# A change to a kernel

A Trainium2 kernel in Tile. Each change is traced through the code before it is run; then its result is given, and at the end why.

## The inputs

From the reference program:

~~~python
D_MODEL = 1024
BATCH = 1
SEQ = 512
DEPTH = 1
DEC_BATCH = 1
DEC_SEQ = 512
PAST_LEN = 128
N_MEM = 256
EPS = 1e-6
S5_WIDTH = D_MODEL // 2
S5_GROUP = 16
S5_GROUPS = S5_WIDTH // S5_GROUP
S5_STATE = 64
DIFF_HEADS = 4
DIFF_DH = D_MODEL // 16
DIFF_VDH = 2 * DIFF_DH
DIFF_QK_WIDTH = 2 * DIFF_HEADS * DIFF_DH
DIFF_WIDTH = DIFF_HEADS * DIFF_VDH
X_HEADS = 4
X_DH = D_MODEL // 8
X_WIDTH = X_HEADS * X_DH
BRANCH_WIDTH = D_MODEL // 2
N_BRANCH = 3
D_FF = -(-8 * D_MODEL // (3 * 256)) * 256
ROPE_THETA = 500000.0
ROPE_DIM = DIFF_DH // 4
Q_BLOCK = 128
IN_SPLITS = (S5_WIDTH,
             S5_WIDTH + DIFF_QK_WIDTH,
             S5_WIDTH + 2 * DIFF_QK_WIDTH,
             S5_WIDTH + 2 * DIFF_QK_WIDTH + DIFF_WIDTH,
             S5_WIDTH + 2 * DIFF_QK_WIDTH + DIFF_WIDTH + X_WIDTH)
IN_COLS = IN_SPLITS[-1] + N_BRANCH * D_MODEL
kernel_name = 'hybrid_s5_diffattn_memory_encoder'
~~~

The reference program's inputs, by name, type and shape:

~~~text
x_prompt: float32 [1, 512, 1024]
x_sample: float32 [1, 512, 1024]
mem_prompt: float32 [1, 256, 1024]
mem_sample: float32 [1, 256, 1024]
norm_mix: float32 [1, 1024]
norm_mem: float32 [1, 1024]
w_in: float32 [1, 1024, 5632]
s5_lambda_re: float32 [1, 2, 32, 64]
s5_lambda_im: float32 [1, 2, 32, 64]
s5_log_step: float32 [1, 2, 32]
s5_b_re: float32 [1, 2, 32, 64, 16]
s5_b_im: float32 [1, 2, 32, 64, 16]
s5_c_re: float32 [1, 2, 32, 16, 64]
s5_c_im: float32 [1, 2, 32, 16, 64]
s5_d: float32 [1, 512]
s5_w_glu: float32 [1, 512, 512]
s5_b_glu: float32 [1, 512]
diff_lambda_q1: float32 [1, 64]
diff_lambda_k1: float32 [1, 64]
diff_lambda_q2: float32 [1, 64]
diff_lambda_k2: float32 [1, 64]
diff_subln: float32 [1, 128]
w_mem_kv: float32 [1, 1024, 1024]
w_up: float32 [1, 3, 512, 1024]
w_out: float32 [1, 1024, 1024]
norm_ffn: float32 [1, 1024]
w_ffn_in: float32 [1, 1024, 5632]
w_ffn_out: float32 [1, 2816, 1024]
norm_final: float32 [1024]
~~~

## The kernel

This version passes the check below. Parts that the changes do not touch are left out, as marked.

~~~python
import math
from contextlib import ExitStack, contextmanager
import numpy as np
import concourse.bass as bass
import concourse.tile as tile
from concourse import mybir
from concourse._compat import with_exitstack
F32 = mybir.dt.float32
F32R = mybir.dt.float32r
I32 = mybir.dt.int32
AF = mybir.ActivationFunctionType
ALU = mybir.AluOpType
AX = mybir.AxisListType
PSUM = bass.MemoryType.PSUM
DRAM = bass.MemoryType.DRAM
P = 128
L = 512
DM = 1024
KD = DM // P
NS = 2
NT = NS * L
EPS = 1e-6
NMEM = 256
FF = 2816
KFF = FF // P
T = 8
NC = L // T
G = 32
VISITS = ((0, 0, 2), (1, 0, 3), (2, 0, 3), (3, 0, 4), (0, 2, 5), (1, 3, 6), (2, 3, 6), (3, 4, 7), (0, 5, 9), (1, 6, 9),
          (2, 6, 9), (3, 7, 9))
NPAIR = 9
NPREP = (16, 28)
NG = (7, 6, 3)
NWARM = 10
SCAN = (33, 40, 47, 53, 60)
ROUND = 12582912.0
# ... lines 37 to 39 left out
    def __init__(self, tc, eng):
        self.tc, self.eng, self.on = tc, eng, False
    def put(self, ins):
        if self.on:
            self.tc.keep_in_program_order(ins)
        return ins
    def matmul(self, *args, **kw):
        return self.put(self.eng.matmul(*args, **kw))
    def transpose(self, *args, **kw):
        return self.put(self.eng.transpose(*args, **kw))
@with_exitstack
def encoder(ctx: ExitStack, tc: tile.TileContext, a, out):
    nc = tc.nc
    V, S, PO, PE = nc.vector, nc.scalar, nc.gpsimd, InOrder(tc, nc.tensor)
    cst = ctx.enter_context(tc.tile_pool(name="cst", bufs=1))
    edge = ctx.enter_context(tc.tile_pool(name="edge", bufs=1, side="right"))
    pad_r = edge.tile([P, 248], F32, name="pad_r")
    V.memset(pad_r, 0.0)
    wp = ctx.enter_context(tc.tile_pool(name="wp", bufs=2))
    rp = ctx.enter_context(tc.tile_pool(name="rp", bufs=2))
    V.memset(rp.tile([P, 184], F32, name="pad_c", bufs=1), 0.0)
    pools = {}
    def open_tags(es, side=None, **tags):
        for tag, n in tags.items():
            pools[tag] = es.enter_context(tc.tile_pool(name=tag, bufs=n, side=side, reuse_waits="tile"))
    def open_banks(**tags):
        bank_es.close()
        for tag, n in tags.items():
            pools[tag] = bank_es.enter_context(tc.tile_pool(name=tag, bufs=n, space=PSUM, reuse_waits="tile"))
# ... lines 69 to 72 left out
    drp = ctx.enter_context(tc.tile_pool(name="drp", bufs=1, space=DRAM))
    def slot(tag, shape=(P, NT), dt=F32, name="sl"):
        return pools[tag].tile(list(shape), dt, tag=tag, name=name)
    def bank(tag="mm"):
        return pools[tag].tile([P, 512], F32, tag=tag, name="bk" + tag)
    def aux():
        return bank("tr")
    ident = cst.tile([P, P], F32, name="ident")
    vec = cst.tile([P, N_VEC], F32, name="vec")
    nc.scalar.dma_start(vec, a["vecs"])
    onec = cst.tile([P, 2], F32, name="onec")
    V.memset(onec, 1.0)
    V.memset(cst.tile([P, 8], F32, name="pad_l"), 0.0)
    epsc = cst.tile([P, 1], F32, name="epsc")
    S.activation(out=epsc, in_=onec[:, 0:1], func=AF.Sqrt)
    S.activation(out=epsc, in_=onec[:, 0:1], func=AF.Copy, scale=EPS)
    def vcol(name, i=0):
        o = VEC[name][0] + i
        return vec[:, o : o + 1]
    def split(hi, lo, src, scale=None):
        if scale is None:
            h = S.copy(hi, src)
            l_ = V.tensor_tensor(out=lo, in0=src, in1=hi.bitcast(F32), op=ALU.subtract)
        else:
            h = S.activation(out=hi, in_=src, func=AF.Copy, scale=scale)
            l_ = V.scalar_tensor_tensor(out=lo, in0=src, scalar=scale, in1=hi.bitcast(F32), op0=ALU.mult, op1=ALU.subtract)
        return h, l_
    last_w = last_s = None
    def weight(src, n=DM, tag=None):
        nonlocal last_w, last_s
        wf = wp.tile([P, DM], F32, tag="wf", name="wf")
        last_w = nc.sync.dma_start(wf[:, :n], src)
        wh, wl = (slot(tag, dt=F32R, name=n_) if tag else wp.tile([P, DM], F32R, tag=n_, name=n_) for n_ in ("wh", "wl"))
        last_s = split(wh[:, :n], wl[:, :n], wf[:, :n])
        return wh, wl
    last_mm = None
    def mm3(outs, wh, wl, xs, k, nk):
        nonlocal last_mm
        ws = slice(k * P, (k + 1) * P)
        for s, (xh, xl) in enumerate(xs):
            PE.matmul(outs[s], wh[:, ws], xh, start=(k == 0), stop=False)
            PE.matmul(outs[s], wh[:, ws], xl, start=False, stop=False)
        for s, (xh, xl) in enumerate(xs):
            last_mm = PE.matmul(outs[s], wl[:, ws], xh, start=False, stop=(k == nk - 1))
    def proj(src, hi, lo, nk=KD, seqs=(0, 1)):
        wh, wl = weight(src, nk * P)
        outs = []
        for s in seqs:
            cs = slice(s * L, (s + 1) * L)
            outs.append(bank())
            for k in range(nk):
                mm3(outs[-1:], wh, wl, [(hi[k][:, cs], lo[k][:, cs])], k, nk)
        return outs
    def sum_sq(acc, x_, first, n=L, eng=PO):
        if first:
            S.square(acc[:, :n], x_)
        else:
            sq = rp.tile([P, L], F32, tag="nsq", name="nsq", bufs=2)
            S.square(sq[:, :n], x_)
            eng.tensor_tensor(out=acc[:, :n], in0=acc[:, :n], in1=sq[:, :n], op=ALU.add)
    def new_acc():
        return rp.tile([P, L], F32, tag="acc", name="acc", bufs=2)
    def rstd(acc, n, nt=4):
        ss = aux()
        for t in range(nt):
            PE.matmul(ss[:, t : t + 1], acc[:, t * P : (t + 1) * P], onec[:, 0:1], start=(t == 0), stop=(t == nt - 1))
        return factor(ss, n, nt)
    def factor(ss, n, nt=4, bias=epsc):
        rs = rp.tile([P, 4], F32, tag="rs", name="rs", bufs=4)
        S.activation(out=rs[:, :nt], in_=ss[:, :nt], func=AF.Sqrt, scale=1.0 / n, bias=bias)
        V.reciprocal(rs[:, :nt], rs[:, :nt])
        bc = aux()
        for t in range(nt):
            PE.transpose(bc[:, t * P : (t + 1) * P], rs[:, t : t + 1].broadcast_to([P, P]), ident)
        return rs, bc
    open_banks(mm=4, tr=4)
    bD = drp.tile([3, 4, P, NT], F32, name="bD")
    gD = drp.tile([24, P, NT], F32, name="gD")
    mD = drp.tile([4, P, 2, L], F32, name="mD")
    yD = drp.tile([512, T, NS, NC], F32, name="yD")
    uD = drp.tile([512, T, NS, NC], F32, name="uD")
# ... lines 154 to 161 left out
    def mem_part(i):
        mt_ = slot("ld", [P, 2, L], name="mt")
        for j in range(2):
            nc.sync.dma_start(mt_[:, j], a["memT"][:, 2 * i + j, :])
            split(mh[i][:, j, :], ml[i][:, j, :], mt_[:, j, :], scale=vcol("norm_mem", 2 * i + j))
    last_sq = None
    def sums(src, tag="wb", ss=None, ts=range(4)):
        nonlocal last_sq
        if ss is None:
            ss = rp.tile([P, 4], F32, tag="ss", name="ss", bufs=3)
        for t in ts:
            tk = slot(tag, [P, DM], name="tk")
            nc.sync.dma_start(tk, src[t])
            last_sq = S.activation(out=tk, in_=tk, func=AF.Square, accum_out=ss[:, t : t + 1])
        return ss
    xt = [slot("su", [P, KD, L], name="xt0"), [slot("wb", [P, 2, L], name="xt1") for _ in range(4)]]
    xt = [[xt[0][:, k] for k in range(KD)], [xt[1][k // 2][:, k % 2] for k in range(KD)], xt[0], xt[1]]
    def x_load(s, ts=range(4)):
        for i in ts:
            nc.sync.dma_start(xt[2][:, 2 * i : 2 * i + 2] if s == 0 else xt[3][i], a["xT"][s, :, 2 * i : 2 * i + 2, :])
    def x_norm(s, bc, ks):
        cs = slice(s * L, (s + 1) * L)
        for k in ks:
            x_ = xt[s][k]
            V.scalar_tensor_tensor(out=x_, in0=x_, scalar=vcol("norm_mix", k), in1=bc, op0=ALU.mult, op1=ALU.mult)
            S.copy(xh[k][:, cs], x_)
            V.tensor_tensor(out=xl[k][:, cs], in0=x_, in1=xh[k].bitcast(F32)[:, cs], op=ALU.subtract)
# ... lines 189 to 208 left out
    def mem_v(c, w):
        wh, wl = w
        if c == 0:
            ob.extend(bank() for _ in range(4))
        for im in [(i,) for i in range(4)] if c == 3 else [range(4)]:
            for n, (x_, w_) in enumerate(((mhk, wh), (mlk, wh), (mhk, wl))):
                for kt in (2 * c, 2 * c + 1):
                    wsl = slice((kt % 2) * L, (kt % 2) * L + L)
                    for i in im:
                        PE.matmul(ob[i], x_[kt][:, i * P : (i + 1) * P], w_[:, wsl], start=(kt == 0 and n == 0),
                                  stop=(kt == KD - 1 and n == 2))
    def queued():
        return tc.issue_after(last_w.ins)
    @contextmanager
    def yielding(sp):
        with tc.issue_after(sp[0].ins), tc.issue_after(sp[1].ins):
            yield
    idle = aux()
    for _ in range(NWARM):
        PE.matmul(idle[:, :P], pad_r[:, :P], pad_r[:, :P], start=True, stop=True)
    wf = wp.tile([P, DM], F32, tag="wf", name="wf")
    wh, wl = (wp.tile([P, DM], F32R, tag=n_, name=n_) for n_ in ("wh", "wl"))
# ... lines 231 to 269 left out
        _, bc = factor(ss1, DM)
# ... lines 271 to 295 left out
    def x_of(k, s):
        return xh[k][:, s * L : (s + 1) * L], xl[k][:, s * L : (s + 1) * L]
# ... lines 298 to 310 left out
    def behind():
        return tc.issue_after(last_mm.ins)
    def gates(n):
        for _ in range(n):
            t = next(todo)
            o = proj(a["w_in"][20 + t], xh, xl)
            gt = slot("ld", name="gt")
            for s in range(NS):
                cs = slice(s * L, (s + 1) * L)
                S.activation(out=gt[:, cs], in_=o[s], func=AF.Tanh, scale=0.5)
            nc.sync.dma_start(gD[t], gt)
    next(s5)
    gates(NG[0])
    next(s5)
    gates(NG[1] + 1 - len(SCAN))
    for i in range(len(SCAN)):
        if i:
            gates(1)
# ... lines 329 to 336 left out
    rpp = res_.enter_context(tc.tile_pool(name="rope", bufs=1, side="right", reuse_waits="tile"))
    rope = []
    for nm in ("c", "s"):
        r_ = rpp.tile([P, L], F32, tag=f"r{nm}", name=f"r{nm}")
# ... lines 341 to 344 left out
    wD = {(m, p): drp.tile([P, n, 2, P], F32, name=f"wD{m}_{p}") for m, p, n in pieces if n}
    def raw_in(raw, m, p, whole=True):
        f = slice(2 * p * P, (2 * p + 2) * P)
        nc.sync.dma_start(raw[:, 1:3], a["w_fo"][m, :, f].rearrange("p (a n) -> p a n", n=P))
        if whole:
            return nc.sync.dma_start(raw[:, 0::3], a["w_fo"][m + 4, :, f].rearrange("p (a n) -> p a n", n=P))
        f = slice((2 * p + 1) * P, (2 * p + 2) * P)
        return nc.sync.dma_start(raw[:, 3], a["w_fo"][m + 4, :, f])
    def raw_sums(raw):
        a21, a11, a12, a22 = (raw[:, i] for i in range(4))
        PO.tensor_tensor(out=a22, in0=a21, in1=a22, op=ALU.add)
        PO.tensor_tensor(out=a21, in0=a11, in1=a21, op=ALU.subtract)
        PO.tensor_tensor(out=a11, in0=a22, in1=a11, op=ALU.subtract)
        return PO.tensor_tensor(out=a12, in0=a12, in1=a11, op=ALU.subtract)
    def prepare(es_, todo_):
        pq = es_.enter_context(tc.tile_pool(name="pq", bufs=1, side="right", reuse_waits="tile"))
        raws = []
        def load():
            if len(raws) < len(todo_):
                raws.append(pq.tile([P, 4, P], F32, tag="raw", name="raw", bufs=4))
                with queued():
                    raw_in(raws[-1], *todo_[len(raws) - 1][:2])
        def part(n_, j, w_):
            m, p, _ = todo_[n_]
            k = w_.shape[1]
            hl = pq.tile([P, k, 2, P], F32R, tag=f"hl{k}", name="hl", bufs=k // 2)
            split(hl[:, :, 0], hl[:, :, 1], w_, scale=0.5)
            nc.sync.dma_start(wD[m, p][:, j : j + k], hl.bitcast(F32))
        for _ in range(3):
            load()
        yield
        for n_, (m, p, k) in enumerate(todo_):
            load()
            if k == 7:
                part(n_, 4, raws[n_][:, 1:4])
            if k == 7 or n_ == 0:
                raw_sums(raws[n_])
                yield
            part(n_, 0, raws[n_])
            if n_ + 1 < len(todo_) and todo_[n_ + 1][2] == 4:
                raw_sums(raws[n_ + 1])
            yield
    def half_piece(behind_=()):
        with ExitStack() as es_:
            for i_ in behind_:
                es_.enter_context(tc.issue_after(i_.ins))
            return next(prep, None)
# ... lines 392 to 395 left out
    for t in range(4):
# ... lines 397 to 402 left out
        V.tensor_tensor(out=ut, in0=ut, in1=yt, op=ALU.mult)
        S.activation(out=ut, in_=ut, func=AF.Tanh, scale=math.sqrt(2.0 / math.pi))
        V.scalar_tensor_tensor(out=yt, in0=ut, scalar=1.0, in1=yt, op0=ALU.add, op1=ALU.mult)
        for s in range(NS):
            split(*(z_[t][:, s * L : (s + 1) * L].rearrange("p (j c) -> p j c", j=T) for z_ in (zh, zl)), yt[:, :, s, :], scale=0.5)
        zs.append(yt)
    gates(NG[2])
    with behind():
        mrs = cst.tile([P, 4], F32, name="mrs")
# ... lines 412 to 415 left out
    bh = rp.tile([P, 4], F32, tag="bh", name="bh")
    V.tensor_scalar_mul(bh, vec[:, VEC["s5_b_glu"][0] : VEC["s5_b_glu"][0] + 4], 0.5)
    for t in range(4):
        o = proj(a["w_glu"][t], zh, zl, 4)
        sg = slot("zt", name="sg")
        for s in range(NS):
            S.activation(out=sg[:, s * L : (s + 1) * L], in_=o[s], func=AF.Tanh, scale=0.5, bias=bh[:, t : t + 1])
        for s in range(NS):
            g_ = sg[:, s * L : (s + 1) * L].rearrange("p (j c) -> p j c", j=T)
# ... lines 425 to 428 left out
    def softmax_parts(pool, col, sc, n, scale, nm, sums=None, bufs=2):
        nonlocal last_x
        nb = col.tile([P, 1], F32, tag=nm + "nb", name="nb")
        V.tensor_reduce(out=nb, in_=sc, axis=AX.X, op=ALU.max, negate=True)
        if scale != 1.0:
            V.tensor_scalar_mul(nb, nb, scale)
        e = pool.tile([P, n], F32, tag=nm + "e", name="e", bufs=bufs)
        sm = col.tile([P, 1], F32, tag=nm + "s", name="sm") if sums is None else sums
        last_x = S.activation(out=e, in_=sc, func=AF.Exp, bias=nb, scale=scale, accum_out=sm)
        if sums is not None:
            return e, sm
        r = col.tile([P, 1], F32, tag=nm + "r", name="r")
# ... lines 441 to 445 left out
    g04 = cst.tile([P, 1], F32, name="g04")
    V.tensor_scalar_mul(g04, vcol("diff_subln"), 0.5 * (1.0 - LAMBDA_INIT))
    mkh, mkl, mvh, mvl = [], [], [], []
    def memory(i):
# ... lines 450 to 452 left out
        if i < 2:
            V.tensor_tensor(out=mt_, in0=mt_, in1=mbc.unsqueeze(1).broadcast_to([P, 2, L]), op=ALU.mult)
            split(th, tl, mt_)
        else:
            for j in range(2):
                split(th[:, j], tl[:, j], mt_[:, j], scale=mrs[:, 2 * i - 4 + j : 2 * i - 3 + j])
        if i < 2:
            mkh.extend(th[:, j] for j in range(2))
# ... lines 461 to 466 left out
    open_banks(mm=2, sc=3, tr=2, oo=1)
    open_tags(phase, xT=1, xr=2)
    xa = phase.enter_context(tc.tile_pool(name="xa", bufs=2, reuse_waits="tile"))
    xcol = phase.enter_context(tc.tile_pool(name="xcol", bufs=2, reuse_waits="tile"))
    pes = ExitStack()
    prep = prepare(pes, pieces[: NPREP[0]])
    next(prep)
    queue = []
    owed = 0
    def fill(n):
        nonlocal owed
        owed += n
        while owed > 0 and queue:
            r = next(queue[0], None)
            if r is None:
                queue.pop(0)
            else:
                owed -= r
        if not queue:
            owed = 0
    def finish(g):
        while any(g is g_ for g_ in queue):
            fill(1)
    def units(src, hi, lo, use, nk=KD):
        wh, wl = weight(src, nk * P)
        for s in range(NS):
            cs = slice(s * L, (s + 1) * L)
            o = bank()
            for k in range(nk):
                mm3([o], wh, wl, [(hi[k][:, cs], lo[k][:, cs])], k, nk)
                if k == nk - 1:
                    use(s, o)
                if k % 2 == 1:
                    yield 6
    def gate_units():
        t = next(todo)
        gt = slot("ld", name="gt")
        def use(s, o):
            S.activation(out=gt[:, s * L : (s + 1) * L], in_=o, func=AF.Tanh, scale=0.5)
        yield from units(a["w_in"][20 + t], xh, xl, use)
        nc.sync.dma_start(gD[t], gt)
    def v_units(hf, res):
        ws = [weight(a["w_v"][hf, c]) for c in range(2)]
        for s in range(NS):
            vh, vl = (slot("v2" if hf == 1 and s == 0 else "v", [P, 4, 256], F32R, n_) for n_ in ("vh", "vl"))
            for i2 in range(2):
                ob = bank()
                for kt in range(KD):
                    wh, wl = ws[kt // 4]
                    wsl = slice(kt % 4 * 256, kt % 4 * 256 + 256)
                    for i in range(2):
                        dst = ob[:, i * 256 : i * 256 + 256]
                        tk = slice(s * L + (2 * i2 + i) * P, s * L + (2 * i2 + i + 1) * P)
                        PE.matmul(dst, xh[kt][:, tk], wh[:, wsl], start=(kt == 0 and i == 0), stop=False)
                        PE.matmul(dst, xh[kt][:, tk], wl[:, wsl], start=False, stop=False)
                        PE.matmul(dst, xl[kt][:, tk], wh[:, wsl], start=False, stop=(kt == KD - 1 and i == 1))
                    if kt == KD - 1:
                        split(*(v_[:, 2 * i2 : 2 * i2 + 2, :].rearrange("p t n -> p (t n)") for v_ in (vh, vl)), ob)
                    if kt % 2 == 1:
                        yield 6
            res.append((vh, vl))
    qs, qs_in = {}, []
    def xq_units(h):
        def use(s, o):
            qs[h, s] = tuple(xa.tile([P, L], F32R, tag=n_, name=n_, bufs=3) for n_ in ("qh", "ql"))
            qs_in[:] = split(*qs[h, s], o)
        return units(a["w_in"][16 + h], xh, xl, use)
    v0, v1, dq0 = [], [], {}
    for _ in xq_units(0):
# ... lines 536 to 539 left out
    lp = phase.enter_context(tc.tile_pool(name="lam", bufs=1, reuse_waits="tile"))
# ... lines 541 to 543 left out
    ld = lp.tile([P, 2], F32, tag="ld", name="ld", bufs=1)
    V.tensor_reduce(out=ld, in_=lv[:, 0:2, :], axis=AX.X, op=ALU.add)
    le = exp_small(nc, lp, ld, 2)
    nlam = cst.tile([P, 1], F32, name="nlam")
    V.tensor_scalar(out=nlam, in0=le[:, 1:2], scalar1=1.0, scalar2=-LAMBDA_INIT, op0=ALU.mult, op1=ALU.add)
    V.tensor_tensor(out=nlam, in0=nlam, in1=le[:, 0:1], op=ALU.subtract)
    xq = {h: xq_units(h) for h in range(1, 4)}
    queue += [xq[1], gate_units(), xq[2], xq[3], v_units(0, v0), gate_units(), units(a["w_in"][4], xh, xl, dq0.__setitem__)]
    PE.on = True
    steps = [(h, s, lt) for h in range(4) for s in range(NS) for lt in range(4)]
    pT, xe, xr_ = {}, {}, {}
    xD = drp.tile([8, 4, 32, 4, 2 * P], F32, name="xD")
    AHEAD = 2
    for i in range(-AHEAD, len(steps) + 4):
        if i + AHEAD < len(steps):
            h, s, lt = steps[i + AHEAD]
            if h and s == lt == 0:
                finish(xq[h])
            ms = slice(s * NMEM, (s + 1) * NMEM)
            qh, ql = (q_[:, lt * P : (lt + 1) * P] for q_ in qs[h, s])
            sc = bank("sc")
            PE.matmul(sc[:, :NMEM], qh, mkh[h][:, ms], start=True, stop=False)
            PE.matmul(sc[:, :NMEM], qh, mkl[h][:, ms], start=False, stop=False)
            PE.matmul(sc[:, :NMEM], ql, mkh[h][:, ms], start=False, stop=True)
            e, r = softmax_parts(xa, xcol, sc[:, :NMEM], NMEM, P ** -0.5, "x", bufs=2)
            V.tensor_scalar_mul(e, e, r)
            if lt == 0:
                xe[h, s] = xa.tile([P, 4, 2, 4, 32], F32, tag="eT", name="eT", bufs=2)
            last_e = last_x, V.transpose(xe[h, s].rearrange("p c j t q -> p j c t q")[:, :, :, lt, :], e)
            if lt == 3:
                raw = xr_[h, s] = slot("xr", [P, 4, 2 * P], F32R, "xpTl")
                eT = xe.pop((h, s))
                dst = xD[2 * h + s]
                for g in range(4):
                    nc.sync.dma_start(dst[:, :, g].rearrange("c k n -> k c n"),
                                      eT[32 * g : 32 * g + 32].rearrange("k c j t q -> k c (j t q)"))
                nc.sync.dma_start(raw.bitcast(F32), dst.rearrange("c k g n -> (c k) g n"))
        fill(9 if i == 0 else 5)
        fill(5)
        if 5 <= i < len(steps) + 3 and steps[i - 3][2] == 3:
            h, s, _ = steps[i - 3]
            lo, hi = xr_.pop((h, s)), slot("xT", [P, 4, 2 * P], F32R, "xpTh")
            split(hi, lo, lo.bitcast(F32))
            pT[h, s] = tuple(t_.rearrange("p g (j n) -> p j g n", j=2) for t_ in (hi, lo))
        if i > 5 and steps[i - 4][2] == 3:
            h, s, _ = steps[i - 4]
            pTh, pTl = pT.pop((h, s))
            oo = bank("oo")
            hs = slice(h * P, (h + 1) * P)
            for j in range(2):
                PE.matmul(oo, mvh[s][:, j, hs], pTh[:, j], start=(j == 0), stop=False)
                PE.matmul(oo, mvh[s][:, j, hs], pTl[:, j], start=False, stop=False)
                PE.matmul(oo, mvl[s][:, j, hs], pTh[:, j], start=False, stop=(j == 1))
            osb = xa.tile([P, L], F32, tag="osb", name="xosb", bufs=1)
            S.copy(osb.rearrange("p (t g q) -> p g t q", t=4, q=32), oo.rearrange("p (g t q) -> p g t q", t=4, q=32))
            nc.sync.dma_start(bD[2, h, :, s * L : (s + 1) * L], osb)
        if i <= len(steps):
            half_piece(last_e)
    while queue:
        fill(6)
    assert next(prep, None) is None
    pes.close()
    phase.close()
    open_banks(mm=2, sc=2, tr=1, oo=1)
    open_tags(phase, v2=2, qk=12, pL=3, pH=1)
    aes = ExitStack()
    ap_ = aes.enter_context(tc.tile_pool(name="att", bufs=2, reuse_waits="tile"))
    acol = aes.enter_context(tc.tile_pool(name="acol", bufs=2, reuse_waits="tile"))
    mask = [(i + 8) if i < 8 else (i - 8 if i < 16 else i) for i in range(32)]
    MAPS = (slice(0, 64), slice(64, P))
    turned, turn_no = [], 0
    def settle(upto=None):
        while turned and (upto is None or turned[0][0] <= upto):
            turned.pop(0)[1]()
    def rotated(is_q):
        hl = tuple(slot("qk", [P, NT], F32R, n_) for n_ in ("rh", "rl"))
        def use(s, o):
            settle()
            hi, lo = (t_[:, s * L : (s + 1) * L] for t_ in hl)
            t1 = ap_.tile([P, L], F32, tag="t1", name="t1", bufs=1)
            V.tensor_tensor(out=t1, in0=o, in1=rope[0], op=ALU.mult)
            t2 = ap_.tile([P, L], F32, tag="t2", name="t2", bufs=1)
            V.stream_shuffle(t2, o, mask)
            PO.tensor_tensor(out=t2, in0=t2, in1=rope[1], op=ALU.mult)
            PO.tensor_tensor(out=t1, in0=t1, in1=t2, op=ALU.add)
            turned.append((turn_no, lambda: split(hi, lo, t1, scale=0.125 if is_q else None)))
        return hl, use
    qk = {}
    def qk_units(h, is_q):
        qk[h, is_q], use = rotated(is_q)
        yield from units(a["w_in"][(4 if is_q else 8) + h], xh, xl, use)
    mg = [None] * KD
    mgh, mgl = [None] * KD, [None] * KD
    def merge_load(n, t):
        yt = slot("ld", name="yt")
        nc.sync.dma_start(yt, bD[n, t])
        return yt
    def merge_split(b, n, t, tag, yt):
        h_, l_ = (slot(tag, [P, NT], F32R, f"{n_}{t}") for n_ in ("yh", "yl"))
        split(h_, l_, yt, scale=(0.125, None, 0.5)[n])
        b[0][t], b[1][t] = h_, l_
    def merge_units(n, b, m, first=False, last=False):
        gt = slot("ld", name="gl")
        nc.sync.dma_start(gt, gD[n * KD + m])
        if first:
            mg[m] = slot("mg", name=f"mg{m}")
        def use(s, o):
            cs = slice(s * L, (s + 1) * L)
            dst = mg[m] if first else gt
            V.scalar_tensor_tensor(out=dst[:, cs], in0=gt[:, cs], scalar=1.0, in1=o, op0=ALU.add, op1=ALU.mult)
        yield from units(a["w_up"][n, m], *b, use, 4)
        if not first:
            PO.tensor_tensor(out=mg[m], in0=mg[m], in1=gt, op=ALU.add)
        if last:
            mgh[m] = slot("ms", [P, NT], F32R, f"mgh{m}")
            mgl[m] = slot("ms", [P, NT], F32R, f"mgl{m}")
            split(mgh[m], mgl[m], mg[m])
    mes, zes = ExitStack(), ExitStack()
    b0, b1, b2 = (([None] * 4, [None] * 4) for _ in range(3))
    b2_in = []
    b1_in = []
    def merges():
        res_.close()
        xp_es.close()
        open_tags(mes, side="right", mg=8, y=8)
        for m in range(KD):
            yield from merge_units(0, b0, m, first=True)
            if 3 <= m < 7:
                with tc.issue_after(last_s[0].ins):
                    merge_split(b2, 2, m - 3, "y", b2_in[m - 3])
            if 2 <= m < 6:
                b2_in.append(merge_load(2, m - 2))
        for m in range(KD):
            yield from merge_units(2, b2, m)
            if m == 2:
                open_tags(zes, side="right", z=4)
            if m in (2, 3):
                merge_split(b1, 1, m - 2, "z", merge_load(1, m - 2))
            elif m in (4, 5):
                b1_in.append(merge_load(1, m - 2))
    qk[0, True], use = rotated(True)
    for s in range(NS):
        use(s, dq0[s])
    for g_ in (qk_units(0, False), qk_units(1, True)):
        for _ in g_:
            pass
    dk = {h: qk_units(h, False) for h in range(1, 4)}
    v1_ = v_units(1, v1)
    queue += [gate_units(), dk[1], qk_units(2, True), gate_units(), dk[2], v1_, qk_units(3, True), gate_units(), dk[3],
              gate_units(), merges()]
    s0, ss, osb = {}, {}, {}
    pl, ods = {}, {}
    eD = drp.tile([16, 4, 32, 4, 2 * P], F32, name="eD")
    def scores(i):
        nonlocal last_e
        h, s, qt = steps[i]
        cs = slice(s * L, (s + 1) * L)
        if h and s == qt == 0:
            finish(dk[h])
        if s == qt == 0:
            settle()
        if qt == 0:
            s0[h, s] = acol.tile([P, 4], F32, tag="s0", name="s0", bufs=3)
        (qh, ql), (kh, kl) = qk[h, True], qk[h, False]
        sc = [pools["sc"].tile([P, 2, L], F32, tag="sc", name="bksc") for _ in range(2)]
        for t in range(2):
            qs_ = slice(s * L + (qt + t) * P, s * L + (qt + t + 1) * P)
            for q_, k_ in ((qh, kh), (qh, kl), (ql, kh)):
                for mp, rows in enumerate(MAPS):
                    PE.matmul(sc[t][:, mp], q_[rows, qs_], k_[rows, cs], start=(k_ is kh and q_ is qh), stop=(q_ is ql))
        eT = ap_.tile([P, 4, 4, 2, 32], F32, tag="eT", name="eT", bufs=1)
        for t in range(2):
            nb = acol.tile([P, 2], F32, tag="dnb", name="nb")
            V.tensor_reduce(out=nb, in_=sc[t], axis=AX.X, op=ALU.max, negate=True)
            e0, e1 = (ap_.tile([P, L], F32, tag=f"d{mp}e", name="e", bufs=2 - mp) for mp in range(2))
            sm0, sm1 = s0[h, s][:, qt + t : qt + t + 1], acol.tile([P, 1], F32, tag="ds", name="sm")
            S.activation(out=e0, in_=sc[t][:, 0], func=AF.Exp, bias=nb[:, 0:1], accum_out=sm0)
            last_x = S.activation(out=e1, in_=sc[t][:, 1], func=AF.Exp, bias=nb[:, 1:2], accum_out=sm1)
            r1 = acol.tile([P, 1], F32, tag="dr", name="r")
# ... lines 723 to 731 left out
    def turn(u):
        lo, hi = pl[u], slot("pH", [P, 4, 2 * P], F32R, "pH")
        split(hi, lo, lo.bitcast(F32))
        pT[u] = tuple(t_.rearrange("p g (j n) -> p j g n", j=4) for t_ in (hi, lo))
    def outputs(u):
        h, s, qt = steps[2 * u]
        if h == 2 and s == 0:
            finish(v1_)
        vh, vl = (v1 if h >= 2 else v0)[s]
        vs = slice((h % 2) * P, (h % 2) * P + P)
        pH, pL = pT.pop(u)
        if qt == 0:
            ods[h, s] = bank("oo")
            osb[h, s] = rp.tile([P, L], F32, tag="nsq", name="osb", bufs=2)
        cs = slice(qt * P, (qt + 2) * P)
        od = ods[h, s][:, cs]
        for j in range(4):
            PE.matmul(od, vh[:, j, vs], pH[:, j, :], start=(j == qt == 0), stop=False)
            PE.matmul(od, vh[:, j, vs], pL[:, j, :], start=False, stop=False)
            PE.matmul(od, vl[:, j, vs], pH[:, j, :], start=False, stop=(j == 3 and qt == 2))
        if qt == 2:
            for a_ in range(2):
# ... lines 754 to 756 left out
    def squares(i):
        h, s, _ = steps[i]
        tr = aux()
        ss[h, s] = rp.tile([P, 4], F32, tag="ss", name="ss", bufs=3)
        for t in range(4):
            PE.transpose(tr[:, t * P : (t + 1) * P], osb[h, s][:, t * P : (t + 1) * P], ident)
        sq = new_acc()
        for t in range(4):
            S.activation(out=sq[:, t * P : (t + 1) * P], in_=tr[:, t * P : (t + 1) * P], func=AF.Square,
                         accum_out=ss[h, s][:, t : t + 1])
        V.scalar_tensor_tensor(out=s0[h, s], in0=s0[h, s], scalar=EPS * P, in1=s0[h, s], op0=ALU.mult, op1=ALU.mult)
        V.tensor_tensor(out=ss[h, s], in0=ss[h, s], in1=s0[h, s], op=ALU.add)
    def normed(i):
        h, s, _ = steps[i]
        _, bc = factor(ss[h, s], P, bias=0.0)
        V.scalar_tensor_tensor(out=osb[h, s], in0=osb[h, s], scalar=g04, in1=bc, op0=ALU.mult, op1=ALU.mult)
        nc.sync.dma_start(bD[1, h, :, s * L : (s + 1) * L], osb[h, s])
    n, first = len(steps), {}
    for i in range(-1, n + 4):
        if i % 2 and i + 1 < n:
            scores(i + 1)
        fill(10 if i < n - 1 else 16)
        settle(turn_no - 2)
        turn_no += 1
        fill(10)
        settle(turn_no - 2)
        turn_no += 1
        if i % 2 and 2 < i <= n + 1:
            outputs(i // 2 - 1)
        if i % 2 == 0 and 1 < i <= n:
            turn(i // 2 - 1)
        if 2 < i <= n + 2 and steps[i - 3][2] == 3:
            squares(i - 3)
        if i > 3 and steps[i - 4][2] == 3:
            normed(i - 4)
        if i in (17, 19, 21, 23):
            t = (0, 1, 3, 2)[(i - 17) // 2]
            with yielding(last_e):
                merge_split(b0, 0, t, "v" if t == 3 else "qk", first[t])
        if i in (15, 17, 19, 21):
            t = (0, 1, 3, 2)[(i - 15) // 2]
            first[t] = merge_load(0, t)
    aes.close()
    while queue:
        fill(24)
    assert next(todo, None) is None
    PE.on = False
    phase.close()
    ves.close()
    open_banks(mm=6, tr=2)
# ... lines 807 to 811 left out
    for m in range(KD):
        for _ in merge_units(1, b1, m, last=True):
            pass
    zes.close()
# ... lines 816 to 820 left out
    aps = aes.enter_context(tc.tile_pool(name="ffs", bufs=1, side="right", reuse_waits="tile"))
    ses = ExitStack()
    open_tags(ses, side="right", x1=4, xr=2, ts=1)
    x1D = drp.tile([KD, P, NT], F32, name="x1D")
    x1 = {}
    accs = [new_acc() for _ in range(NS)]
    def out_tile(m, s, w):
        cs = slice(s * L, (s + 1) * L)
        xr = slot("xr", [P, L], name="xr")
        nc.sync.dma_start(xr, a["xT"][s, :, m, :])
        ps = bank()
        for k in range(KD):
            mm3([ps], w[0], w[1], [(mgh[k][:, cs], mgl[k][:, cs])], k, KD)
        V.tensor_tensor(out=x1[m][:, cs], in0=ps, in1=xr, op=ALU.add)
        nc.sync.dma_start(x1D[m, :, cs], x1[m][:, cs])
        sum_sq(accs[s], x1[m][:, cs], m == 0)
    last_p = None
    def quad_sums(xa_, xb_, tag="ts", third=PO):
        nonlocal last_p
        b11, b12, b21, b22 = xa_[:, 0:L], xa_[:, L:NT], xb_[:, 0:L], xb_[:, L:NT]
        t_ = slot(tag, [P, 4, L], name="ts")
        V.tensor_tensor(out=t_[:, 0], in0=b12, in1=b11, op=ALU.subtract)
        last_p = third.tensor_tensor(out=t_[:, 2], in0=b22, in1=b12, op=ALU.subtract)
        V.tensor_tensor(out=t_[:, 1], in0=b22, in1=t_[:, 0], op=ALU.subtract)
        V.tensor_tensor(out=t_[:, 3], in0=b21, in1=t_[:, 1], op=ALU.subtract)
        return t_
    def quad_room(i):
        j = i // 2 % 2
        return slot(f"th{j}", [P, 7, L], F32R, "th"), slot(f"tl{j}", [P, 7, L], F32R, "tl")
    last_q = None
    def quad_split(i, xa_, xb_, t_):
        nonlocal last_q
        th, tl = quad_room(i)
        split(th[:, 0], tl[:, 0], xa_[:, 0:L])
        split(th[:, 1:3].rearrange("p a n -> p (a n)"), tl[:, 1:3].rearrange("p a n -> p (a n)"), xb_)
        split(th[:, 3:5], tl[:, 3:5], t_[:, 0:2])
        last_q = split(th[:, 5:7], tl[:, 5:7], t_[:, 2:4])
        return th, tl
    def operands(i, third=PO):
        xa_, xb_ = x1[i], x1[i + 4]
        S.activation(out=xa_, in_=xa_, func=AF.Copy, scale=vcol("norm_ffn", i))
        V.tensor_scalar_mul(xb_, xb_, vcol("norm_ffn", i + 4))
        return quad_split(i, xa_, xb_, quad_sums(xa_, xb_, third=third))
    H = 4 * P
    last_ws = None
    def weights4(i):
        nonlocal last_w, last_ws
        a1, a2 = (wp.tile([P, DM], F32, tag="wf", name="wf") for _ in range(2))
# ... lines 869 to 871 left out
        def sp(pool, src, sfx, *names):
            n = len(names) * H
            nonlocal last_s
            wh, wl = (pool.tile([P, DM], F32R, tag=t_ + sfx, name=t_, bufs=2) for t_ in ("wh", "wl"))
            last_s = split(wh[:, :n], wl[:, :n], src)
            for j, nm in enumerate(names):
                res[nm] = (wh[:, j * H : (j + 1) * H], wl[:, j * H : (j + 1) * H])
# ... lines 879 to 912 left out
    last_d = PO.tensor_copy(rp.tile([P, 4], F32, tag="rs", name="mark", bufs=4)[:, :1], ops[-1][1].bitcast(F32)[:, 6, L - 1 :])
    ses.close()
    ap2 = phase.enter_context(tc.tile_pool(name="ffn", bufs=1, reuse_waits="tile"))
    fes = ExitStack()
    aD = [drp.tile([P, NT], F32, name=f"aD{i}") for i in range(KFF)]
    def product(ps, w, o, ks=range(4)):
        wh, wl = w
        for k in ks:
            th, tl = ops[k]
            ws_ = slice(k * P, (k + 1) * P)
            PE.matmul(ps, wh[:, ws_], th[:, o], start=(k == 0), stop=False)
            PE.matmul(ps, wh[:, ws_], tl[:, o], start=False, stop=False)
            PE.matmul(ps, wl[:, ws_], th[:, o], start=False, stop=(k == 3))
    SEVEN = (("A11", 0), ("S2", 4), ("A12", 1), ("S3", 5), ("S1", 3), ("A22", 6), ("S4", 2))
# ... lines 927 to 949 left out
    def summed(tag, p_, other, bufs=1):
        nonlocal last_sum
        t_ = (rp if tag == "nsq" else ap2).tile([P, L], F32, tag=tag, name=tag, bufs=bufs)
        last_sum = V.tensor_tensor(out=t_, in0=p_, in1=other, op=ALU.add)
        return t_
    def quadrants(ps, p0, other=("up", "gf")):
        nonlocal last_c
        p1 = ap2.tile([P, L], F32, tag="p1", name="p1")
        last_c = S.copy(p1, p0)
        u2 = summed("u2", next(ps), p1)
        c11 = summed("gf", next(ps), p1, 2)
        u3 = summed("u3", next(ps), u2)
        p5 = next(ps)
        u4 = summed("p1", p5, u2)
        c22 = summed("up", p5, u3, 2)
        c21 = summed(other[0], next(ps), u3, 2)
        return c11, summed(other[1], next(ps), u4, 2), c21, c22
    def act_pair(p, tag="ts", third=PO):
        xa_, xb_ = slot("ld", name="fa"), slot("ld", name="fb")
        nc.sync.dma_start(xa_, aD[2 * p])
        nc.sync.dma_start(xb_, aD[2 * p + 1])
        return xa_, xb_, quad_sums(xa_, xb_, tag, third)
    def all7(i):
        wg = weights4(i)
        with yielding(last_q):
            w = next(wg)
        with tc.issue_after(last_p.ins if i > 1 else last_d.ins):
            for _ in wg:
                pass
        return w
    nxt_w, last_t = res0, None
    for i in range(KFF):
# ... lines 982 to 1001 left out
        ac = ap2.tile([P, NT], F32, tag="ac", name="ac")
        def activate(s, gf, up):
            nonlocal last_t
            cs = slice(s * L, (s + 1) * L)
            V.tensor_tensor(out=gf, in0=gf, in1=accs[s], op=ALU.mult)
            last_t = S.activation(out=ac[:, cs], in_=gf, func=AF.Tanh, scale=0.5)
            PO.tensor_tensor(out=up, in0=up, in1=accs[s], op=ALU.mult)
            V.scalar_tensor_tensor(out=ac[:, cs], in0=ac[:, cs], scalar=1.0, in1=gf, op0=ALU.add, op1=ALU.mult)
            V.tensor_tensor(out=ac[:, cs], in0=ac[:, cs], in1=up, op=ALU.mult)
# ... lines 1011 to 1031 left out
    def pair_in():
        pairs.append(quad_split(len(pairs), *act_pair(len(pairs))))
    nb = KFF - 2 * NPAIR
    kept, lasts = [], []
    def last_rows(m):
        return a["w_fo"][m, :, 2 * NPAIR * P :]
    def keep(n):
        if not kept:
            lasts.extend(quad_room(NPAIR + 1))
        for _ in range(n):
            i = len(kept)
            if i % 2 == 0:
                lasts[2:] = [slot("ld", [P, 2, L], name="fw")]
            k0, k1, raw = lasts
            with queued():
                nc.sync.dma_start(raw[:, i % 2], last_rows(i))
            kept.append((k0[:, i - 1], k1[:, i - 1], raw[:, i % 2]) if i else raw[:, 0])
    n_w, last_7, last_h, last_r = 0, None, None, None
    def w_room(n):
        nonlocal n_w
        n_w += 1
        tag = ("wf", "wf", "wh", "wl", "wh", "wl")[n_w % 6]
        return wp.tile([P, DM], F32R, tag=tag, name="w7")[:, : n * 2 * P].rearrange("p (j h c) -> p j h c", h=2, c=P)
# ... lines 1055 to 1086 left out
    n_p, held = 0, []
# ... lines 1088 to 1159 left out
    PE.on = False
    def ones(ss, sq, n, start=False, stop=False):
        for t in range(n // P):
            PE.matmul(ss[:, t : t + 1], sq[:, t * P : (t + 1) * P], onec[:, 0:1], start=(start and t == 0),
                      stop=(stop and t == n // P - 1))
    def column_sums(acc, n):
        ss = aux()
        ones(ss, acc, n, True, True)
        return ss
    def scaled(m, c0, n):
        S.activation(out=y[m][:, c0 : c0 + n], in_=y[m][:, c0 : c0 + n], func=AF.Copy, scale=vcol("norm_final", m))
# ... lines 1171 to 1197 left out
    for c, n in ((0, L), (L, L // 2), (L + L // 2, L // 2)):
        acc = new_acc()
        for m in range(KD):
            if c == 0:
                if m == 0:
                    wh, wl = (wp.tile([P, DM], F32R, tag=n_, name=n_) for n_ in ("wh", "wl"))
# ... lines 1204 to 1223 left out
            sq = rp.tile([P, L], F32, tag="nsq", name="nsq", bufs=2)
# ... lines 1225 to 1238 left out
LAMBDA_INIT = 0.8 - 0.6 * math.exp(-0.3 * 0)
VEC = {}
N_VEC = 0
# ... lines 1242 to 1245 left out
def exp_small(nc, pool, x, n):
    V = nc.vector
    def tl(nm):
        return pool.tile([P, n], F32, tag=f"ex{n}{nm}", name="ex" + nm, bufs=1)
# ... lines 1250 to 1264 left out
def s5_gen(k):
    tc, nc, a, slot, aux, drp, ident = k.tc, k.nc, k.a, k.slot, k.aux, k.drp, k.ident
    V, S, PO, PE = nc.vector, nc.scalar, nc.gpsimd, nc.tensor
    st, pre, rt = ExitStack(), ExitStack(), ExitStack()
    k.open_tags(st, su=1)
    sp = st.enter_context(tc.tile_pool(name="s5", bufs=1, reuse_waits="tile"))
    cp = rt.enter_context(tc.tile_pool(name="s5c", bufs=1, side="right", reuse_waits="tile"))
    V.memset(cp.tile([P, 64], F32, name="pad_s"), 0.0)
    k.open_tags(rt, side="right", it=3, wb=6)
    k.open_tags(pre, mem=5)
    pp = pre.enter_context(tc.tile_pool(name="s5p", bufs=1, reuse_waits="tile"))
    yield
    lr, li, ls = (pp.tile([P, G], F32, tag="m_" + n_, name=n_) for n_ in ("lr", "li", "ls"))
# ... lines 1278 to 1280 left out
    def sm(nm, n=G):
        return pp.tile([P, n], F32, tag="m_" + nm, name=nm)
# ... lines 1283 to 1287 left out
    E = sm("E")
# ... lines 1289 to 1317 left out
    pr = pp.tile([P, 9, G], F32, name="pr")
    pi = pp.tile([P, 9, G], F32, name="pi")
# ... lines 1320 to 1324 left out
    V.scalar_tensor_tensor(out=pi[:, 1, :], in0=E, scalar=1.0, in1=sn, op0=ALU.add, op1=ALU.mult)
    def cmul(eng, outr, outi, ar, ai, br, bi, t1, t2):
        eng.tensor_tensor(out=t1, in0=ar, in1=br, op=ALU.mult)
        eng.tensor_tensor(out=t2, in0=ai, in1=bi, op=ALU.mult)
        eng.tensor_tensor(out=outr, in0=t1, in1=t2, op=ALU.subtract)
        eng.tensor_tensor(out=t1, in0=ar, in1=bi, op=ALU.mult)
        eng.tensor_tensor(out=t2, in0=ai, in1=br, op=ALU.mult)
        eng.tensor_tensor(out=outi, in0=t1, in1=t2, op=ALU.add)
    ta, tb = (pp.tile([P, 512], F32, name=n_) for n_ in ("ta", "tb"))
# ... lines 1334 to 1351 left out
    br, bi = pp.tile([P, G, 16], F32, name="br"), pp.tile([P, G, 16], F32, name="bi")
    cr, cn = cp.tile([P, G, 16], F32, name="cr"), cp.tile([P, G, 16], F32, name="cn")
# ... lines 1354 to 1359 left out
    b_r, b_i = cp.tile([P, G, 16], F32, name="b_r"), cp.tile([P, G, 16], F32, name="b_i")
# ... lines 1361 to 1363 left out
    qr, qi = cp.tile([P, 8, G], F32, name="qr"), cp.tile([P, 8, G], F32, name="qi")
    xr_, xi_ = cp.tile([P, 8, G], F32, name="xr_"), cp.tile([P, 8, G], F32, name="xi_")
# ... lines 1366 to 1370 left out
    l8r = sp.tile([P, 2, G, NS], F32, name="l8r")
    l8i = sp.tile([P, 2, G, NS], F32, name="l8i")
# ... lines 1373 to 1378 left out
    def by_group(v, o):
        return v[:, 8 * o : 8 * o + 8, :].unsqueeze(2).broadcast_to(sh4)
    def by_token(v, o):
        return v[:, :, 8 * o : 8 * o + 8].rearrange("p e g -> p g e").unsqueeze(3).broadcast_to(sh4)
    def cprod(tag, ar, ai, xr, xi, sub):
        tiles = [slot(tag, [P, 8, 8 if sub else 9, 16], name=n_) for n_ in ("cxr", "cxi")]
        for o_, x1, x2, op in ((tiles[0], ar, ai, ALU.subtract if sub else ALU.add), (tiles[1], ai, ar, ALU.add if sub else ALU.subtract)):
            o_ = o_[:, :, 0:8, :]
            t1 = slot(tag, sh4, name="ct1")
            V.tensor_tensor(out=t1, in0=x1, in1=xr, op=ALU.mult)
            V.tensor_tensor(out=o_, in0=x2, in1=xi, op=ALU.mult)
            V.tensor_tensor(out=o_, in0=t1, in1=o_, op=op)
        return tiles
    def input_weights(o):
        res = []
        for w_ in cprod("it", by_group(b_r, o), by_group(b_i, o), by_token(qr, o), by_token(qi, o), True):
            w_ = w_.rearrange("p g e h -> p (g e h)")
            t_ = slot("wb", [P, 8 * P], name="wb")
            for g4 in range(2):
                tr = aux()
                for g in range(4):
                    PE.transpose(tr[:, g * P : (g + 1) * P], w_[:, (4 * g4 + g) * P : (4 * g4 + g + 1) * P], ident)
                S.copy(t_[:, g4 * 512 : g4 * 512 + 512], tr)
            res.append(t_)
        return res
    wbs = [input_weights(o) for o in range(3)]
    yield
    gD = drp.tile([G, 16, 15, 16], F32, name="gD5")
    cD = drp.tile([4, 2, P, 8, 144], F32, name="cD")
    l48 = cp.tile([P, 2, 8, 48], F32, name="l48")
    PO.memset(l48, 0.0)
    V.memset(cp.tile([P, 160], F32, name="pad_s"), 0.0)
    def output_weights(o):
# ... lines 1412 to 1430 left out
        for g4, kp in enumerate(kps):
            gk = cp.tile([112, 2, 144], F32, tag="gk", name="gk", bufs=2)
# ... lines 1433 to 1447 left out
    ss = st.enter_context(tc.tile_pool(name="s5s", bufs=1, reuse_waits="tile"))
    st_t = ss.tile([P, 2, G, NS, NC], F32, name="st")
# ... lines 1450 to 1468 left out
    for i in range(2, NC):
        p_ = sp.tile([P, 2, G * NS], F32, tag="p_", name="p_")
        q_ = sp.tile([P, 2, G * NS], F32, tag="q_", name="q_")
# ... lines 1472 to 1481 left out
    def kernels_in(o):
        w_ = slot("ow", [P, 8, P], name="w_")
        gv = gD[8 * o : 8 * o + 8].rearrange("g h t q -> h g (t q)")
        for j in range(8):
            nc.sync.dma_start(w_[j * 16 : (j + 1) * 16], gv[:, :, (7 - j) * 16 : (7 - j) * 16 + 128])
        return w_
    def c_in(o):
        c_r, c_n = (slot("oc", [P, 8, 144], name=n_) for n_ in ("c_r", "c_n"))
        nc.sync.dma_start(c_r, cD[o, 0])
        nc.sync.dma_start(c_n, cD[o, 1])
        return c_r, c_n
# ... lines 1493 to 1523 left out
def _tok(x):
    return x.reshape(NC, T, *x.shape[1:]).swapaxes(0, 1).reshape(L, *x.shape[1:])
def _mtiles(w):
    K, M = w.shape
    return np.ascontiguousarray(w.reshape(K // P, P, M // P, P).transpose(2, 1, 0, 3)).reshape(M // P, P, K)
def _moving(w, kc):
    K, N = w.shape
    return np.ascontiguousarray(w.reshape(K // (P * kc), kc, P, N).transpose(0, 2, 1, 3)).reshape(K // (P * kc), P, kc * N)
def _cols(v):
    return v.reshape(-1, P).T
def _rope():
    inv = (1.0 / (500000.0 ** (np.arange(0, 16, 2, dtype=np.float64) / 16.0))).astype(np.float32)
    ang = (np.arange(L, dtype=np.float32)[:, None] * inv[None, :]).astype(np.float64)
    cos, sin = _tok(np.cos(ang)), _tok(np.sin(ang))
    c, s = np.ones((P, L)), np.zeros((P, L))
    for b in (0, 64):
        c[b : b + 8], c[b + 8 : b + 16] = cos.T, cos.T
        s[b : b + 8], s[b + 8 : b + 16] = -sin.T, sin.T
    c, s = c.astype(np.float32), s.astype(np.float32)
    return {"rope_c": c, "rope_s": s}
# ... lines 1544 to 1582 left out
def unlayout(o):
    y = o.transpose(0, 3, 2, 1).reshape(NS, T, NC, DM).swapaxes(1, 2).reshape(NS, 1, L, DM)
    return np.ascontiguousarray(y[0]), np.ascontiguousarray(y[1])
def kernel(**inputs):
    import concourse.bacc as bacc
    from concourse.bass_utils import run_bass_kernel_spmd
    arrays = {"in_" + k_: v_ for k_, v_ in layout(inputs).items()}
    nc = bacc.Bacc("TRN2", target_bir_lowering=False, num_devices=1, dynamic_dma_scratch_size=1024)
    a = {k_[3:]: nc.dram_tensor(k_, v_.shape, F32, kind="ExternalInput").ap() for k_, v_ in arrays.items()}
    out = nc.dram_tensor("out_y", (NS, P, KD, L), F32, kind="ExternalOutput").ap()
    with tile.TileContext(nc, schedule_with_timeline_sim=True) as tc:
        encoder(tc, a, out)
    r = run_bass_kernel_spmd(nc, [arrays], core_ids=[0])
    return unlayout(r.results[0]["out_y"])
~~~

## The check

Each version is built for the chip and then run in the instruction-level simulator with its race detector on. The run must end, and the outputs must be finite and agree with the reference within bounds. A version can fail by a data race, a semaphore race, a deadlock, NaN or inf, wrong values, a read of memory that it has not written, or a refusal by the build. The simulator fills memory that was never written with NaN and refuses most reads of bytes that still belong to an earlier tile. Tile gives a tile its slot at its first write; tiles of one tag take their slots in the order in which the code first writes them, while other ready work may be reordered; a deadlock over slots is found when the kernel is built.

## Change 1, to the kernel above

~~~diff
--- before.py
+++ after.py
@@ -554,7 +554,7 @@
     pT, xe, xr_ = {}, {}, {}
     xD = drp.tile([8, 4, 32, 4, 2 * P], F32, name="xD")
     AHEAD = 2
-    for i in range(-AHEAD, len(steps) + 4):
+    for i in range(-AHEAD, len(steps) + 5):
         if i + AHEAD < len(steps):
             h, s, lt = steps[i + AHEAD]
             if h and s == lt == 0:
@@ -580,13 +580,13 @@
                 nc.sync.dma_start(raw.bitcast(F32), dst.rearrange("c k g n -> (c k) g n"))
         fill(9 if i == 0 else 5)
         fill(5)
-        if 5 <= i < len(steps) + 3 and steps[i - 3][2] == 3:
-            h, s, _ = steps[i - 3]
+        if 6 <= i < len(steps) + 4 and steps[i - 4][2] == 3:
+            h, s, _ = steps[i - 4]
             lo, hi = xr_.pop((h, s)), slot("xT", [P, 4, 2 * P], F32R, "xpTh")
             split(hi, lo, lo.bitcast(F32))
             pT[h, s] = tuple(t_.rearrange("p g (j n) -> p j g n", j=2) for t_ in (hi, lo))
-        if i > 5 and steps[i - 4][2] == 3:
-            h, s, _ = steps[i - 4]
+        if i > 6 and steps[i - 5][2] == 3:
+            h, s, _ = steps[i - 5]
             pTh, pTl = pT.pop((h, s))
             oo = bank("oo")
             hs = slice(h * P, (h + 1) * P)
@@ -612,10 +612,10 @@
     mask = [(i + 8) if i < 8 else (i - 8 if i < 16 else i) for i in range(32)]
     MAPS = (slice(0, 64), slice(64, P))
     turned, turn_no = [], 0
-    def settle(upto=None):
-        while turned and (upto is None or turned[0][0] <= upto):
-            turned.pop(0)[1]()
-    def rotated(is_q):
+    def settle(upto=None, head=4):
+        while turned and (turned[0][0] <= upto if upto is not None else any(t_[1] <= head for t_ in turned)):
+            turned.pop(0)[2]()
+    def rotated(h, is_q):
         hl = tuple(slot("qk", [P, NT], F32R, n_) for n_ in ("rh", "rl"))
         def use(s, o):
             settle()
@@ -626,11 +626,11 @@
             V.stream_shuffle(t2, o, mask)
             PO.tensor_tensor(out=t2, in0=t2, in1=rope[1], op=ALU.mult)
             PO.tensor_tensor(out=t1, in0=t1, in1=t2, op=ALU.add)
-            turned.append((turn_no, lambda: split(hi, lo, t1, scale=0.125 if is_q else None)))
+            turned.append((turn_no, h, lambda: split(hi, lo, t1, scale=0.125 if is_q else None)))
         return hl, use
     qk = {}
     def qk_units(h, is_q):
-        qk[h, is_q], use = rotated(is_q)
+        qk[h, is_q], use = rotated(h, is_q)
         yield from units(a["w_in"][(4 if is_q else 8) + h], xh, xl, use)
     mg = [None] * KD
     mgh, mgl = [None] * KD, [None] * KD
@@ -681,7 +681,7 @@
                 merge_split(b1, 1, m - 2, "z", merge_load(1, m - 2))
             elif m in (4, 5):
                 b1_in.append(merge_load(1, m - 2))
-    qk[0, True], use = rotated(True)
+    qk[0, True], use = rotated(0, True)
     for s in range(NS):
         use(s, dq0[s])
     for g_ in (qk_units(0, False), qk_units(1, True)):
@@ -689,7 +689,7 @@
             pass
     dk = {h: qk_units(h, False) for h in range(1, 4)}
     v1_ = v_units(1, v1)
-    queue += [gate_units(), dk[1], qk_units(2, True), gate_units(), dk[2], v1_, qk_units(3, True), gate_units(), dk[3],
+    queue += [dk[1], gate_units(), qk_units(2, True), v1_, dk[2], qk_units(3, True), gate_units(), dk[3], gate_units(),
               gate_units(), merges()]
     s0, ss, osb = {}, {}, {}
     pl, ods = {}, {}
@@ -701,7 +701,7 @@
         if h and s == qt == 0:
             finish(dk[h])
         if s == qt == 0:
-            settle()
+            settle(head=h)
         if qt == 0:
             s0[h, s] = acol.tile([P, 4], F32, tag="s0", name="s0", bufs=3)
         (qh, ql), (kh, kl) = qk[h, True], qk[h, False]
~~~

### Trace

**Step 1. The diff, hunk by hunk.**
- Memory-attention loop bound: `len(steps) + 4` becomes `+ 5`, so i runs -2..36.
- The `xT` split moves from index i-3 to i-4 and the `oo` matmuls from i-4 to i-5. This touches tags `xr` (2), `xT` (1), bank `oo` (1), `xa` tile `osb`.
- `settle` gains `head`, entries of `turned` become triples, `rotated` gains `h`. This touches tag `qk` (12), `t1`, `t2` (one slot each).
- `qk_units` and the direct call `rotated(0, True)` pass `h`.
- The second queue is reordered: `dk[1]` leads, and `v1_` moves ahead of `dk[2]`. This touches banks `mm` (2), tags `v`, `v2` (2), `qk`, `wp`.
- `scores` calls `settle(head=h)` in place of `settle()`.

**Step 2. Indices of the memory loop.** Steps with lt == 3 are j = 3, 7, ..., 31. Scores for j come at i = j-2, the split at i = j+4, the outputs at i = j+5. First: j=3 has its raw DMA at i=1, split at 7, matmuls at 8. Middle: j=15 gives 13, 19, 20. Last: j=31 gives 29, 35, 36. The guard `i < len(steps) + 4` admits 35 and keeps `steps[i - 4]` at 31. At i=36 the access `steps[36 - 5]` is 31 and the range end 37 includes it. Lower guards give i-4 ≥ 2 and i-5 ≥ 2, so no negative index. `pT` is filled one trip before it is popped.

**Step 3. Do `xr` and `xT` still suffice?** `xr` holds two slots. Raw tiles are requested at i = 1, 5, 9. The third, at i=9, needs j=3 released; its last readers are the `pTl` matmuls at i=8, which precede it in program order. `xT` has one slot: j=7 is split at i=11, after the j=3 matmuls at i=8. The margin is one trip, and it holds for every period of four. The bank `oo` is used once per four trips, as is `osb`. Fine.

**Step 4. Does the new `settle` lose a split?** With `upto=None, head=4`, every entry has head ≤ 3, so `any(...)` stays true until the list is empty, which is the old drain. `use` calls it before creating a new `t1`, so at most one entry is ever pending. With `head=h` in `scores`, an entry of a later head may remain. Are the operands of head h always split? `qk[h, True]` precedes `dk[h]` in the new queue for h = 2, 3, and `qk_units(1, True)` ran earlier; `finish(dk[h])` forces both. Any pending entry with head ≤ h is popped before the matmuls. The lambda closes over its own `hi`, `lo`, `t1`; the slot `t1` is protected by that drain. Pops use index `[2]`, and `turned[0][0]` is still the turn number. Closed.

**Step 5. Slots of `qk`.** Order of first writes: 0T, 0F, 1T, 1F, 2T, 2F fill all 12; 3T takes the slots of head 0. Head 0 is last read by `scores(6)`, at i=5. 3T begins after cumulative cost 288, reached at i=13. No trouble.

**Step 6. Costs of the new queue.** A `units` generator yields 6 four times per sequence: 48. `v_units` yields 6 four times for each of two `i2` and two `s`: 96, of which s=1 is the second 48. The new cumulative ends are `dk[1]` 48, gate 96, `qk_units(2, True)` 144, `v1_` 240, `dk[2]` 288. `owed` starts at 0, since the earlier queue was emptied. Each trip with i < 31 runs `fill(10)` twice, so by the end of trip i the budget is 20·(i+2).

**Step 7. When does `v1_` write tag `v`?** In `v_units`, hf=1, s=0 uses `slot("v2"...)`; s=1 uses `"v"`. Its first split comes just before the fourth yield of s=1, i2=0, the yield that starts at cumulative 144+48+18 = 210. Budget exceeds 210 at i=9 (220). The i2=1 split starts at 234, reached at i=10 (240). `dk[2]` begins once the budget passes 240, at i=11.

Which slots can the pair for s=1 take? `v0` took four tiles of `v`: vh, vl for s=0 and s=1. The depth of `v` is opened in a left-out line. The printed uses point to four: `v2=2` exists exactly to hold the one pair of `v1` that would not fit, and `merge_split(b0, ..., "v" if t == 3 ...)` at i=23 takes one further pair. With a depth of four, the new pair takes the slots of `v0[0]`.

**Step 8. When is `v0[0]` last read?** `outputs(u)` uses `v0[s]` for h < 2. For s=0 the last is h=1, qt=2: steps 8..11, so u=5. `outputs(i // 2 - 1)` gives u=5 at i=13, after that trip's fills. So the split at i=9 waits for matmuls that are emitted at i=13.

**Step 9. Can PE reach those matmuls?** `PE.on = True`, and `put` calls `keep_in_program_order`, so PE matmuls cannot be reordered by the scheduler. `bank()` draws from `mm=2`, used here only by the generators. v1 s=1 i2=0 takes bank A, i2=1 bank B. Both are released only by the `split` that reads `ob`, and those splits wait for the `v` slots. The next bank request is the first matmul of `dk[2]` at i=11, which needs A. It precedes `outputs(5)` in PE order. The cycle: `dk[2]` matmul → bank A → split into `vh` → `v0[0]` slot → `outputs(5)` matmuls → PE order behind the `dk[2]` matmul.

Does reordering on the vector or scalar engine break it? No: every edge is a slot, bank or PE order edge.

**Step 10. Does the earlier order agree with this reading?** There `v1_` spanned 240 to 336, s=1 from 288, first split at cumulative 306, reached at i=14 (budget 320). `outputs(5)` at i=13 was already emitted. So the old order cleared the slots by one trip, which fits a depth of four. The new order is 96 units, nearly five trips, earlier.

**Step 11. Remaining places.** `wp` still rotates two weights: `v1_` holds both through its run, and `dk[2]` waits for their readers, all earlier on PE. Gates draw `next(todo)` lazily, so names stay in order. `outputs(8)` calls `finish(v1_)`, harmless.

**Step 12. Weighing.** The loop shift, the `settle` filter and the `qk` slots hold. The queue move puts the second half of `v1_` ahead of the last reader of `v0[0]`, with only two `mm` banks on an ordered PE. The only uncertainty is the unseen depth of `v`. The forecast is that the build finds a slot deadlock.

Verdict before the run: it deadlocks (chance of passing: 8 in 100).

### Result

The version deadlocked.

~~~text
DeadlockException: Deadlock detected!
Tile vh_5903 (needed by I-6002, InstTensorCopy from kernel.py::94) is waiting for a slot of tag 'v' of pool 'v' (bufs=4); all of that tag's slots are held by vh_4365, vh_4616, vl_4366, vl_4617.
Tile bkmm_6139 (needed by I-6140, InstMatmult from kernel.py::47) is waiting for a slot of tag 'mm' of pool 'mm' (bufs=2); all of that tag's slots are held by bkmm_5905, bkmm_6004.
Tile wf_6746 (needed by I-6747, InstDMACopy from kernel.py::104) is waiting for a slot of tag 'wf' (without tag= or offset=, a tile's tag is its name) of pool 'wp' (bufs=2); all of that tag's slots are held by wf_6426, wf_6583.
Tile wh_6428 (needed by I-6430, InstTensorCopy from kernel.py::94) is waiting for a slot of tag 'wh' (without tag= or offset=, a tile's tag is its name) of pool 'wp' (bufs=2); all of that tag's slots are held by wh_6135, wh_6279.
Tile pH_6215 (needed by I-6216, InstTensorCopy from kernel.py::94) is waiting for a slot of tag 'pH' (without tag= or offset=, a tile's tag is its name) of pool 'pH' (bufs=1); all of that tag's slots are held by pH_6069.
If the tiles on a line above must be live at the same time, raise bufs= for their tag or give some of them another tag.
  line 1593, in kernel: with tile.TileContext(nc, schedule_with_timeline_sim=True) as tc:
~~~

## Trying a fix

Steps 7 to 9 found it: vh_5903 is `v1_`'s second pair, waiting on the four `v` slots; bkmm_6139 is the next `mm` request, with bkmm_5905 and bkmm_6004 held ahead of `outputs(5)`. Restoring a gate and `dk[2]` before `v1_` supplies the needed distance.

~~~diff
--- before.py
+++ after.py
@@ -690,5 +690,5 @@
     dk = {h: qk_units(h, False) for h in range(1, 4)}
     v1_ = v_units(1, v1)
-    queue += [dk[1], gate_units(), qk_units(2, True), v1_, dk[2], qk_units(3, True), gate_units(), dk[3], gate_units(),
+    queue += [dk[1], gate_units(), qk_units(2, True), gate_units(), dk[2], v1_, qk_units(3, True), gate_units(), dk[3],
               gate_units(), merges()]
     s0, ss, osb = {}, {}, {}
~~~

`v1_` now starts at 240 and its first `v` split at 306, reached at i=14, after `outputs(5)` at i=13. Moving only `dk[2]` would give 192 to 288, so the next bank request would still come at i=13 before the outputs. From 192 on, the queue matches the passing kernel; `dk[1]` still leads. The remaining risks are the shifted memory loop and the filtered `settle`, whose counts hold. Chance of passing: 88 in 100.

The patched version passed the check.

The run confirms the new queue order: the slot deadlock is gone and no second fault showed; the patched version was not run on a chip. It cures the fault, and gives up the placing of `v1_` ahead of `dk[2]`, while `dk[1]` still leads. The shifted memory loop and the filtered `settle` passed only together with it, so neither is proven alone.

## Why change 1 failed

Tile releases a tile's slot only after all of that tile's accessors. Where `keep_in_program_order` holds the last of them behind a request for a bank that the waiting work occupies, no order of issue exists. Before the change, `v1_` stood at 240 to 336, so its first split into `v` was emitted one trip after the last reader of `v0[0]`, and that distance protected these lines.

On a chip. The build stops while the instructions are being ordered, so no program exists and nothing reaches a chip.

The trace in hindsight. The forecast was right. Steps 7 to 9 decided it. One detail of step 7 is false: the `merge_split` with `t == 3`, which takes tag `v`, falls at i=21, since `(0, 1, 3, 2)[(21 - 17) // 2]` is 3, and not at i=23; the forecast does not depend on it. Step 7 rested on a left-out line for the depth of `v`; the message settles it with `bufs=4`. Step 9 named `outputs(5)`, and `outputs(4)`, also a reader of `v0[0]`, is emitted at i=11 after the fills, so it likely stands behind the same matmul. The loop shift and the `settle` filter, examined in steps 2 to 4, stand unchanged in the patched version, whose pass shows no fault in them in the simulator.

To carry over. When work is moved earlier in a queue that is interleaved with a loop, count the trip at which it first writes each shared tag against the trip at which the slot's last reader is emitted. Where an in-order engine must issue that reader after a request for banks held by the waiting work, the build deadlocks.
